# A change to a kernel

A Trainium2 kernel in raw Bass. Each change is traced through the code before it is run; then its result is given, and at the end why.

## The inputs

From the reference program:

~~~python
D_MODEL = 1024
BATCH = 1
SEQ = 256
DEPTH = 2
N_HEADS = 16
HEAD_DIM = D_MODEL // N_HEADS
Q_BLOCK = 128
POOL_WINDOWS = (2, 4, 8, 16)
N_POOL_GROUPS = len(POOL_WINDOWS)
POOL_CH = D_MODEL // N_POOL_GROUPS
N_EXPERTS = 32
N_EXPERT_GROUPS = 4
EXPERTS_PER_GROUP = N_EXPERTS // N_EXPERT_GROUPS
TOPK_GROUPS = 1
TOP_K = 2
D_FF_EXPERT = D_MODEL // 2
EXPERT_BLOCK = 256
N_MIXERS = 2
N_ATTN = (DEPTH + 1) // 2
N_POOL = DEPTH // 2
RMS_EPS = 1e-6
N_EVEN = (DEPTH + 1) // 2
N_ODD = DEPTH // 2
M_WIDTH = D_MODEL // 2
M_HEADS = 4
M_HEAD_DIM = M_WIDTH // M_HEADS
M_CONV = 4
QKV_BLOCK = 4
M_CHUNK = 64
S_WIDTH = D_MODEL // 2
S_GROUP = 16
S_GROUPS = S_WIDTH // S_GROUP
S_STATE = 64
DT_MIN = 1e-3
DT_MAX = 1e-1
IN_EVEN = 2 * M_WIDTH + S_WIDTH
MIX_EVEN = M_WIDTH + S_WIDTH
H_EXPAND = 128
H_HEADS = D_MODEL // H_EXPAND
H_WIDTH = H_HEADS * H_EXPAND
H_CHUNK = 64
IN_ODD = 4 * H_WIDTH
D_FF = -(-8 * D_MODEL // (3 * 256)) * 256
EPS = 1e-6
_drawn_inputs = setup_inputs
def setup_inputs(seed=0):
    out = dict(first_inputs(seed))
    for name, value in second_inputs(seed + 1).items():
        if name != "x":
            out[name + "_2"] = value
    return out
def setup_inputs(seed=0):
    import zlib
    import numpy as np
    out = dict(_drawn_inputs(seed))
    spreads = {}
    factors = {'ab_conv_b_2': 4.808,
     'ab_a_re_2': 200.0,
     'ab_b_glu_2': 27.221,
     'c_lb_raw_2': 7.749,
     'ab_a_im_2': 31.6,
     'ab_log_dt_2': 34.472,
     'ab_b_re_2': 43.696,
     'ab_b_im_2': 43.944,
     'ab_c_re_2': 43.12,
     'ab_c_im_2': 44.504}
    for name, (base, spread) in spreads.items():
        noise = np.random.default_rng([zlib.crc32(name.encode()), seed]).standard_normal(out[name].shape)
        drawn = base * np.exp(spread * noise) if base else spread * noise
        out[name] = __import__('jax').numpy.asarray(drawn.astype(out[name].dtype))
    for name, factor in factors.items():
        out[name] = (out[name] * factor).astype(out[name].dtype)
    return out
~~~

## The kernel

This version passes the check below. Parts that the changes do not touch are left out, as marked.

~~~python
from contextlib import ExitStack
import numpy as np
import concourse.bass as bass
from concourse import mybir
ALU = mybir.AluOpType
ACT = mybir.ActivationFunctionType
F32 = mybir.dt.float32
I32 = mybir.dt.int32
U32 = mybir.dt.uint32
AX = mybir.AxisListType
P = 128
D = 1024
S = 256
TT = S // P
KD = D // P
N_HEADS, HEAD_DIM = 16, 64
# ... lines 17 to 38 left out
def pooling_bands():
    s, t = np.arange(P)[:, None], np.arange(BAND)[None, :]
    bands = []
    for w in WINDOWS:
        inside = (s <= t) & (s > t - w)
        bands.append(inside / np.minimum(t + 1, w) - (s == t))
        bands.append((inside / w - (s == t))[:, :P])
    return np.concatenate(bands, 1)
def shape_constants():
    p = np.arange(P)[:, None]
    c = np.arange(P)[None, :]
    parts = {
        "ident": np.eye(P),
        "chunk_rows": np.arange(P)[:, None] % (P // 4) == np.arange(12),
        "ones": np.ones((P, P)),
        "upto": (p <= c),
        "before": (p < c),
        "mask_ts": np.where(c > p, NEG, 0.0),
        "mask_st": np.where(p > c, NEG, 0.0),
        "iota": np.broadcast_to(c, (P, P)),
        "bands": pooling_bands(),
        "fold": (np.arange(32)[None, :] == p % 32),
        "quads": (np.repeat(np.arange(32), 4)[None, :] == p // 4),
        "half": (np.arange(2)[None, :] == p // 64),
        "odd16": (np.arange(2)[None, :] == (p // 16) % 2),
# ... lines 64 to 69 left out
    return np.concatenate([np.asarray(a, np.float32) for a in parts.values()], 1), where
# ... lines 71 to 78 left out
        self.eng, self.sem, self.n = eng, sem, 0
# ... lines 80 to 95 left out
    def add(self, key, source, k, n, loads=1, slot=None):
# ... lines 97 to 117 left out
def build_program(nc, A, out):
    with ExitStack() as ctx:
        def sb(name, shape, dt=F32):
            return ctx.enter_context(nc.sbuf_tensor(name, shape, dt))
        def sem(name):
            return ctx.enter_context(nc.semaphore(name))
# ... lines 124 to 127 left out
        hT = sb("hT", [P, KD, S])
        arena = sb("arena", [P, 17 * 1024])
# ... lines 130 to 134 left out
        ps = ctx.enter_context(nc.psum_tensor("ps", [P, 8, 512], F32))
        def const(name, rows=P):
            at, n = CONSTANT_AT[name]
            return consts[0:rows, at:at + n]
        ident, ones = const("ident"), const("ones")
        col_at, n = {}, 0
        for name, rows in VECTORS:
            if n % P + rows > P:
                n += P - n % P
            col_at[name] = n
            n += rows
# ... lines 146 to 152 left out
        def carve(start=0, limit=TABLES):
            at = [start]
            def take(*shape, dt=F32):
                n = int(np.prod(shape))
# ... lines 157 to 172 left out
        uses = {"norm": 0, "scaled norm": 0, "turned norm": 0, "normed residual": 0}
# ... lines 174 to 197 left out
        def keep_busy(pe, count, bank):
            for _ in range(count):
                pe.matmul(ps[:, bank, 0:S], const("upto"), consts[:, 0:S], start=True, stop=True, skip_group_check=True)
        loaded = sem("loaded")
# ... lines 202 to 205 left out
        def load_vectors(eng, names):
            for name, rows in names:
# ... lines 208 to 210 left out
                eng.dma_start(vector_rows[at % P:at % P + rows, at // P, :],
                              flat.rearrange("(r n) -> r n", n=P)).then_inc(loaded, 16)
        half = len(VECTORS) // 2
        n_loads = 2 + len(VECTORS) + 4
        def start_sp(sp):
            sp.dma_start(consts[:, :], A["consts"]).then_inc(loaded, 16)
            sp.wait_ge(rows_cleared, 1)
            load_vectors(sp, VECTORS[:half])
            for layer in range(2):
                sp.dma_start(ada_b_by4[:, layer].rearrange("p (n k) -> p n k", k=4),
                             A["ada_b"][layer, 3 * D:5 * D].rearrange("(n p k) -> p n k", p=P, k=4)).then_inc(loaded, 16)
                sp.dma_start(ffn_g_by4[:, layer].rearrange("p (n k) -> p n k", k=4),
                             A["norm_ffn_g"][layer].rearrange("(n p k) -> p n k", p=P, k=4)).then_inc(loaded, 16)
        stream.append(start_sp)
        def start_act(act):
            act.dma_start(x[:, :, :], A["x"][0].rearrange("(t p) d -> p t d", p=P)).then_inc(loaded, 16)
            act.wait_ge(rows_cleared, 1)
            load_vectors(act, VECTORS[half:])
            act.wait_ge(cols_ready, 1)
            act.activation(col("c", 0, 8), col("c", 0, 8), ACT.Silu)
        def start_pe(pe):
            pe.wait_ge(loaded, 16 * n_loads)
            for j in range(3):
                pe.transpose(ps[:, 0, j * P:(j + 1) * P], vector_rows[:, j, :], ident).then_inc(rows_turned, 1)
        def start_dve(dve):
            dve.memset(vector_rows[:, :, :], 0.0).then_inc(rows_cleared, 1)
            dve.wait_ge(rows_turned, 3)
            dve.tensor_copy(cols[:, 0:VECTOR_COLS], ps[:, 0, 0:VECTOR_COLS]).then_inc(cols_ready, 1)
        stage(start_pe, start_act, start_dve)
        take = carve(TABLES, 17 * 1024)
        BT, CT = take(2, 4, P), take(2, 4, P)
        pc = take(5, S_PAIRS)
        turn_c, turn_s, turn_t = take(S_PAIRS), take(S_PAIRS), take(S_PAIRS)
        take = carve(LOW, TABLES)
        cosT, sinT = take(S_PAIRS, S), take(S_PAIRS, S)
        take = carve(LOW)
        pool_row, pool_w, pool_gain = take(D), take(KD, 256), take(D)
        take = carve(14720)
        router, router_bias = take(KD, N_EXPERTS), take(N_EXPERTS)
        router_loaded = sem("router_loaded")
        def s5_parameters():
            take = carve(9216, 11264)
            r16, par = take(8, P), take(5, P)
            take = carve(11904)
            b_in, bb = take(2, S_PAIRS, S_GROUP), take(2, S_PAIRS, S_GROUP)
            b_wide = take(2, 512)
# ... lines 257 to 266 stand in the diff
            def s5_loads(pool):
                pool.dma_start(router.rearrange("p (h k) e -> p h k e", h=2),
                               A["router_w"].rearrange("(h p k) e -> p h k e", h=2, k=4)).then_inc(router_loaded, 16)
                pool.dma_start(router_bias, A["router_bias"].partition_broadcast(P)).then_inc(router_loaded, 16)
                pool.dma_start(a_re, A["ab_a_re_2"][0].rearrange("(r g) n -> r (g n)", g=2)).then_inc(s5_loaded, 16)
                pool.dma_start(a_im, A["ab_a_im_2"][0].rearrange("(r g) n -> r (g n)", g=2)).then_inc(s5_loaded, 16)
                pool.dma_start(ldt[:, 0:2], A["ab_log_dt_2"][0].rearrange("(r g) -> r g", g=2)).then_inc(s5_loaded, 16)
                for n, name in enumerate(("ab_b_re_2", "ab_b_im_2")):
                    pool.dma_start(b_in[:, n, :, :], A[name][0].rearrange("(r g) n p -> (g n) r p", g=2)).then_inc(s5_wide_loaded, 16)
                for n, name in enumerate(("ab_c_re_2", "ab_c_im_2")):
                    pool.dma_start(c_in[:, n, :, :], A[name][0].rearrange("(c g) p n -> (g p) c n", c=4)).then_inc(s5_wide_loaded, 16)
# ... lines 278 to 284 stand in the diff
            TWO_PI = 2 * np.pi
            C1 = 6.28125
            C2 = float(np.float32(np.round((TWO_PI - C1) * 2 ** 20) / 2 ** 20))
            C3 = float(np.float32(TWO_PI - C1 - C2))
            ROUND = 1.5 * 2 ** 23
            PI_DOWN = 3.1415925
            def s5_args(dve):
                v = chain["dve"]
                v(dve.memset(par, 0.0))
                dve.wait_ge(dt_ready, 1)
                v(dve.tensor_copy(dt.rearrange("p (g n) -> p g n", g=2), ldt[:, 2:4].unsqueeze(2).to_broadcast([R, 2, S_STATE])))
                v(dve.tensor_tensor(x1, a_re, dt, ALU.mult))
                v(dve.tensor_tensor(x2, a_im, dt, ALU.mult))
                v(dve.tensor_scalar(x3, x2, 1.0 / TWO_PI, None, ALU.mult))
                v(dve.tensor_scalar(x3, x3, ROUND, None, ALU.add))
                v(dve.tensor_scalar(x3, x3, -ROUND, None, ALU.add))
                for c in (C1, C2, C3):
# ... lines 302 to 308 stand in the diff
                v(dve.tensor_tensor(x1, rowp[0], rowp[1], ALU.mult))
                v(dve.tensor_scalar(x1, x1, -1.0, None, ALU.add))
                v(dve.tensor_tensor(x2, rowp[0], rowp[2], ALU.mult))
                v(dve.tensor_tensor(x3, a_re, a_re, ALU.mult))
                v(dve.tensor_tensor(x4, a_im, a_im, ALU.mult))
                v(dve.tensor_tensor(x3, x3, x4, ALU.add))
                v(dve.reciprocal(dt, x3))
                v(dve.tensor_tensor(x3, x1, a_re, ALU.mult))
                v(dve.tensor_tensor(x4, x2, a_im, ALU.mult))
                v(dve.tensor_tensor(x3, x3, x4, ALU.add))
                v(dve.tensor_tensor(rowp[3], x3, dt, ALU.mult))
# ... lines 320 to 326 stand in the diff
                act.copy(pc[:, 4, :], ps[:, 1, 0:R])
            def s5_second(pool):
                v = chain["pool"]
                pool.wait_ge(s5_wide_loaded, 64)
                shape = [P, R, S_GROUP]
                g_re, g_im = (pc[:, n, :].unsqueeze(2).to_broadcast(shape) for n in (3, 4))
                v(pool.tensor_tensor(bb[:, 0], b_in[:, 0], g_re, ALU.mult))
                v(pool.tensor_tensor(b_tmp, b_in[:, 1], g_im, ALU.mult))
                v(pool.tensor_tensor(bb[:, 0], bb[:, 0], b_tmp, ALU.subtract))
                v(pool.tensor_tensor(bb[:, 1], b_in[:, 1], g_re, ALU.mult))
                v(pool.tensor_tensor(b_tmp, b_in[:, 0], g_im, ALU.mult))
                v(pool.tensor_tensor(bb[:, 1], bb[:, 1], b_tmp, ALU.add))
                for n in range(2):
                    wide = b_wide[:, n, :].rearrange("p (r g c) -> p r g c", r=R, g=2)
                    for g in range(2):
                        v(pool.tensor_scalar(wide[:, :, g, :], bb[:, n], const("half")[:, g:g + 1], None, ALU.mult))
                    wide = c_wide[:, n, :].rearrange("p (c g n) -> p c g n", c=4, g=2)
                    for g in range(2):
                        ins = pool.tensor_scalar(wide[:, :, g, :], c_in[:, n], const("odd16")[:, g:g + 1], 1.0 - 2.0 * n,
                                                ALU.mult, ALU.mult)
                        if n or g:
                            pass
                        v(ins) if not (n and g) else ins.then_inc(wide_ready, 1)
            def s5_matrices(act):
                act.wait_ge(turned, WIDE_TURNED)
                for n in range(2):
# ... lines 353 to 359 stand in the diff
            def s5_pe_wide(pe):
                pe.wait_ge(wide_ready, 1)
                for n in range(2):
                    for c in range(4):
                        pe.transpose(ps[:, 4 + n, c * P:(c + 1) * P], b_wide[:, n, c * P:(c + 1) * P], ident)
                        ins = pe.transpose(ps[:, 6 + n, c * P:(c + 1) * P], c_wide[:, n, c * P:(c + 1) * P], ident)
                ins.then_inc(turned, 1)
            wide_turned_at = (turned, WIDE_TURNED)
            return s5_loads, s5_act, s5_args, s5_first, s5_pe_turn, s5_columns, s5_second, s5_pe_wide, s5_matrices, wide_turned_at
        def s5_tables(pool):
            v = chain["pool"]
            R = S_PAIRS
            half_tmp = hT.rearrange("p k s -> p (k s)").rearrange("p (q s) -> p q s", q=S_PAIRS)
            v(pool.memset(cosT[:, :, 0:1], 1.0))
            v(pool.memset(sinT[:, :, 0:1], 0.0))
            v(pool.tensor_copy(turn_c, pc[:, 1, :]))
            v(pool.tensor_copy(turn_s, pc[:, 2, :]))
            m = 1
            while m < S:
                shape = [P, R, m]
                c, s = (a.unsqueeze(2).to_broadcast(shape) for a in (turn_c, turn_s))
                co, si, tmp = cosT[:, :, 0:m], sinT[:, :, 0:m], half_tmp[:, :, 0:m]
                v(pool.tensor_tensor(tmp, si, s, ALU.mult))
                v(pool.tensor_tensor(cosT[:, :, m:2 * m], co, c, ALU.mult))
                v(pool.tensor_tensor(cosT[:, :, m:2 * m], cosT[:, :, m:2 * m], tmp, ALU.subtract))
                v(pool.tensor_tensor(tmp, co, s, ALU.mult))
                v(pool.tensor_tensor(sinT[:, :, m:2 * m], si, c, ALU.mult))
                v(pool.tensor_tensor(sinT[:, :, m:2 * m], sinT[:, :, m:2 * m], tmp, ALU.add))
                m *= 2
# ... lines 389 to 423 left out
        def condition_dve(dve, layer, third, pair, acc, parts=PARTS):
# ... lines 425 to 428 left out
            for k, half in parts:
                c, cs = col("c", 2 * pair + k), slice(1024 * half, 1024 * half + 1024)
# ... lines 431 to 450 left out
        def condition_turn(pe, count, n0, n1):
            pe.wait_ge(mod_rows_copied, count)
            for j in range(4):
                ins = pe.matmul(ps[:, COND, 12 * j:12 * j + n1 - n0], mod_rows[:, j * P:(j + 1) * P],
                                const("chunk_rows")[:, n0:n1], start=True, stop=True)
            if n1 == 12:
                for j in range(4):
                    ins = pe.matmul(ps[:, COND, 64 + 4 * j:64 + 4 * (j + 1)], mod_rows.rearrange("q (p k) -> q k p", k=4)[:, j, :],
                                    const("chunk_rows")[:, 6:10], start=True, stop=True)
# ... lines 460 to 494 left out
        norm_signals = [sem(f"norm_{n}") for n in ("summed", "meaned", "rooted", "scaled", "turned")]
# ... lines 496 to 500 left out
        class norm_steps:
            def __init__(self, scale_cols=None, shift_cols=None, turn=True, by4=False, x_at=None, bank=4, scaled=True):
                self.scale_cols, self.shift_cols, self.by4, self.x_at, self.bank = scale_cols, shift_cols, by4, x_at, bank
                self.u, self.turns = TT * uses["norm"], 4 * uses["turned norm"]
                self.scaled = TT * uses["scaled norm"]
                uses["norm"] += 1
                uses["turned norm"] += turn
# ... lines 508 to 511 left out
            def turned_to(self, k, t):
                on_dve = k in self.BY_DVE
                at = (self.BY_DVE if on_dve else self.BY_ACT).index(k) * P
                return hT[:, k, t * P:(t + 1) * P], ps[:, self.bank + 2 * t + on_dve, at:at + P]
# ... lines 516 to 597 left out
        def attention():
# ... lines 599 to 602 left out
            queue = iter(BY_DVE)
            for c in range(6):
                ring.add(("attn_in", c), columns(w_in, 512 * c, 512), KD, 512)
                for _ in range(AFTER[c]):
                    add_condition_dve(*next(queue))
                if c == 3:
                    ring.add(("attn_f",), columns(w_in, 3 * D, N_HEADS), KD, N_HEADS)
            for n in range(4, 12):
                add_condition(1, *divmod(n, 4))
            acc = [xn.rearrange("p t d -> p (t d)"), gates.rearrange("p t d -> p (t d)")]
            for c in range(2):
                ring.add(("attn_out", c), columns(w_o, 512 * c, 512), KD, 512)
            stream.append(stream_units(n0, len(ring.units)))
            take = carve(1024)
            qkT = take(16, S)
            v_tok = take(TT, D)
            oT = take(KD, S)
            probs = take(2, 2, S)
            probsT = take(2, 512)
            lf = take(TT, N_HEADS)
            F = take(TT, N_HEADS)
            t1, t2, t3 = take(TT, N_HEADS), take(TT, N_HEADS), take(TT, N_HEADS)
            fbias = take(N_HEADS)
            nFT = take(S)
            mx, top, nb, rs, ri = (take(16, 2) for _ in range(5))
            p_ready, p_taken = sem("attn_proj_ready"), sem("attn_proj_taken")
            bias_loaded = sem("attn_bias_loaded")
            BANKS = 7
            F_TILE, SUM_BANK, TURN_BANK, ROW_BANK = 16, 0, 1, 4
# ... lines 632 to 637 stand in the diff
                before = [m for m in range(n) if bank_of(m) == bank]
                if before:
                    pe.wait_ge(p_taken, before[-1] + 1)
            def gate_sums_pe(pe):
                bank_free(pe, SUM_BANK)
                pe.wait_ge(gate_rows, 1)
                pe.matmul(ps[:, SUM_BANK, 0:16], const("upto"), lf[:, 0, :], start=True, stop=True)
                pe.matmul(ps[:, SUM_BANK, 16:32], ones, lf[:, 0, :], start=True, stop=False)
                pe.matmul(ps[:, SUM_BANK, 16:32], const("upto"), lf[:, 1, :], start=False, stop=True).then_inc(gate_sums, 1)
            def gate_turn_pe(pe):
                pe.wait_ge(gate_rows, 2)
                for t in range(TT):
                    ins = pe.transpose(ps[0:N_HEADS, SUM_BANK, 256 + t * P:256 + (t + 1) * P], F[:, t, :], ident)
                ins.then_inc(gate_sums, 1)
            def values_pe(pe, n, w, t, ks):
                if ks[0] == 0:
                    bank_free(pe, bank_of(n), n)
                for k in ks:
                    ins = pe.matmul(ps[:, bank_of(n), :], hT[:, k, t * P:(t + 1) * P], w[:, k, :],
                                    start=(k == 0), stop=(k == KD - 1))
                if ks[-1] == KD - 1:
                    ins.then_inc(p_ready, 1)
            def proj_pe(pe):
                for c in range(4):
                    w = ring.take(pe, ("attn_in", c))
                    for j in range(4):
                        n = 4 * c + j
                        bank_free(pe, bank_of(n), n)
                        for k in range(KD):
                            ins = pe.matmul(ps[:, bank_of(n), 0:S], w[:, k, j * P:(j + 1) * P], hT[:, k, :],
                                            start=(k == 0), stop=(k == KD - 1))
                        ins.then_inc(p_ready, 1)
                    release(pe, 1 + AFTER[c])
                    if c == 2:
# ... lines 672 to 685 stand in the diff
                w = ring.take(pe, ("attn_in", 5))
                values_pe(pe, 19, w, 0, range(4))
                condition_rows_summed(pe, 8, 2, acc[1], False, True)
                condition_summed(pe)
                values_pe(pe, 19, w, 0, range(4, KD))
                gate_turn_pe(pe)
                condition_turn(pe, 2, 4, 12)
                bank_free(pe, TURN_BANK)
                bank_free(pe, TURN_BANK + 1)
                s5_pe_turn(pe)
                values_pe(pe, 20, w, 1, range(4))
                bank_free(pe, ROW_BANK)
                bank_free(pe, ROW_BANK + 1)
                pe.wait_ge(mod_ready, 2)
                gate_row(pe, 0, 0, ROW_BANK)
                values_pe(pe, 20, w, 1, range(4, KD))
                release(pe, 1 + AFTER[5])
            def proj_dve(dve):
                v = chain["dve"]
                def keys(n):
                    dve.wait_ge(p_ready, n + 1)
                    dve.tensor_copy(qkT[:, n, :], ps[:, bank_of(n), 0:S]).then_inc(p_taken, 1)
                def values(n):
                    c, t = divmod(n - F_TILE - 1, 2)
                    dve.wait_ge(p_ready, n + 1)
                    dve.tensor_copy(v_tok[:, t, c * 512:(c + 1) * 512], ps[:, bank_of(n), :]).then_inc(p_taken, 1)
                def condition_unit(m):
                    condition_dve(dve, *BY_DVE[m], acc[BY_DVE[m][1] == 2])
# ... lines 714 to 719 stand in the diff
                        condition_unit(n // 2)
                    if n == 6:
# ... lines 722 to 730 stand in the diff
                condition_unit(7)
                dve.wait_ge(b, 1)
                v(dve.tensor_scalar(t1, t1, 0.0, None, ALU.min))
                dve.tensor_tensor(lf, t1, t2, ALU.subtract).then_inc(gate_rows, 1)
                values(17)
                dve.wait_ge(acc_summed, 1)
                condition_unit(8)
                values(18)
                dve.wait_ge(gate_sums, 1)
                dve.tensor_copy(F, ps[:, SUM_BANK, 0:32].rearrange("p (t h) -> p t h", t=TT)).then_inc(gate_rows, 1)
                condition_rows(dve, 2)
                condition_unit(9)
                dve.wait_ge(gate_sums, 2)
                dve.tensor_scalar(nFT[0:N_HEADS, :], ps[0:N_HEADS, SUM_BANK, 256:512], -8.0, None, ALU.mult)
                values(19)
                condition_finish(dve, 2, 0, 4, 12)
                condition_unit(10)
                condition_unit(11)
                values(20)
            def proj_act(act):
                act.dma_start(fbias, A["attn_f_bias"].partition_broadcast(P).rearrange("p a h -> p (a h)")).then_inc(bias_loaded, 16)
                s5_act(act)
                act.wait_ge(p_taken, F_TILE + 1)
                act.activation(t3, t2, ACT.Exp).then_inc(a, 1)
                act.wait_ge(a, 1)
                act.activation(t2, t3, ACT.Ln, bias=1.0).then_inc(b, 1)
                s5_columns(act)
                take_gate_row(act, 1, gates[:, 0, :], ROW_BANK)
            stage(proj_pe, proj_act, proj_dve, s5_loads)
            scored, biased, exped, normed = sem("attn_scored"), sem("attn_biased"), sem("attn_exped"), sem("attn_normed")
            turned, copied, mixed, stored = sem("attn_turned"), sem("attn_copied"), sem("attn_mixed"), sem("attn_stored")
            N = 16
            def scores(pe, i):
# ... lines 764 to 767 left out
                for j in range(2):
                    rows = slice(64 * j, 64 * j + 64)
                    bank = ps[:, 2 * (i % 2) + j, :]
                    o = bank[:, 0:keys]
                    pe.matmul(o, qkT[rows, pair, qt * P:(qt + 1) * P], qkT[rows, 8 + pair, 0:keys], start=True, stop=False)
                    h = 2 * pair + j
                    pe.matmul(o, ident[:, h:h + 1].to_broadcast([P, P]), nFT[:, 0:keys], start=False, stop=False)
                    ins = pe.matmul(bank[:, qt * P:keys], ident, const("mask_ts"), start=False, stop=True)
                ins.then_inc(scored, 1)
            def weigh(pe, i):
# ... lines 778 to 785 left out
                ins.then_inc(turned, 1)
            def mix(pe, i):
# ... lines 788 to 791 left out
                for j in range(2):
                    h = 2 * pair + j
                    for kt in range(qt + 1):
                        m = j * (qt + 1) + kt
                        ins = pe.matmul(ps[64 * j:64 * j + 64, 6, 0:P], v_tok[:, kt, h * 64:(h + 1) * 64],
                                        probsT[:, i % 2, m * P:(m + 1) * P], start=(kt == 0), stop=(kt == qt))
# ... lines 798 to 827 left out
            def heads_act(act):
                for i in range(N):
# ... lines 830 to 832 left out
                    if i >= 2:
                        act.wait_ge(turned, i - 1)
# ... lines 835 to 837 left out
            def heads_dve(dve, after):
                v = chain["dve"]
                for i in range(N + 3):
# ... lines 841 to 859 left out
                    if 2 <= i < N + 2:
                        m = i - 2
                        n = 2 * (m // 8 + 1) * P
                        dve.wait_ge(turned, m + 1)
                        if m >= 2:
                            dve.wait_ge(mixed, m - 1)
                        dve.tensor_copy(probsT[:, m % 2, 0:n], ps[:, 4 + m % 2, 0:n]).then_inc(copied, 1)
# ... lines 867 to 873 left out
                for t in range(TT):
                    for c in range(2):
                        half = slice(512 * c, 512 * c + 512)
# ... lines 877 to 888 left out
        quad_w = const("bands")[:, 768:816].rearrange("p (n c e) -> p n c e", n=3, c=4)
        w_if = const("bands")[:, 816:912].rearrange("p (k n) -> p k n", k=12)
        b_if = const("bands")[:, 912:920]
# ... lines 892 to 897 left out
        def experts(layer, lead):
            lead_pe, lead_act, lead_dve, lead_pool, x_at = lead
            norm = norm_steps(gain[:, layer, 1, :], mod[:, layer, 3, :], by4=True, x_at=x_at)
            turns = uses["turned norm"]
            G, H = gain[:, layer, 1, :], mod[:, layer, 3, :]
            rows = ((2, 0, 1, gates[:, 1, :]), (3, 1, 0, pool_row)) if layer == 0 else ((4, 1, 1, gates[:, 1, :]),)
# ... lines 904 to 937 left out
            spare = take(768) if layer == 0 else const("bands")[:, 0:768]
# ... lines 939 to 951 left out
            def gate_rows_pe(pe):
                for count, of, g, _ in rows:
# ... lines 954 to 957 left out
            def gate_rows_act(act):
                for count, _, _, row in rows:
# ... lines 960 to 966 left out
            def route_pe(pe):
                pe.wait_ge(router_loaded, 32)
                wait_h(pe, turns)
                for r in range(2):
                    for g in range(4):
                        ins = pe.matmul(ps[32 * g:32 * g + 32, 0, 0:S], router[:, 4 * r + g, :], hT[:, 4 * r + g, :],
# ... lines 973 to 975 left out
                for t in range(TT):
                    ins = pe.matmul(ps[:, 1, t * 32:(t + 1) * 32], by_part[:, t * P:(t + 1) * P], const("fold"),
# ... lines 978 to 983 left out
                pe.matmul(ps[:, 1, 0:32], const("before"), member[:, 0, :], start=True, stop=True)
                pe.matmul(ps[:, 1, 32:64], ones, member[:, 0, :], start=True, stop=False)
                pe.matmul(ps[:, 1, 32:64], const("before"), member[:, 1, :], start=False, stop=True)
                pe.matmul(ps[:, 1, 64:96], ones, member[:, 0, :], start=True, stop=False)
                pe.matmul(ps[:, 1, 64:96], ones, member[:, 1, :], start=False, stop=True).then_inc(ranked, 1)
            def route_dve(dve):
                v = chain["dve"]
                iota_e = const("iota")[:, 0:N_EXPERTS]
# ... lines 992 to 1011 left out
                v(dve.tensor_tensor(group_mask, const("iota")[:, 0:4].unsqueeze(1).to_broadcast([P, TT, N_GROUPS]),
# ... lines 1013 to 1032 left out
                v(dve.tensor_scalar(far, rank_of, SLOTS - 0.5, float(2 * N_EXPERTS * P), ALU.is_ge, ALU.mult))
                v(dve.scalar_tensor_tensor(out=dest, in0=chosen_f, scalar=float(SLOTS), in1=rank_of, op0=ALU.mult, op1=ALU.add))
# ... lines 1035 to 1044 left out
            def table_dve(dve):
                v = chain["dve"]
                iota_e = const("iota")[:, 0:N_EXPERTS]
                one_block, two_blocks = float(SLOTS), float(2 * SLOTS)
                last = float(P * FIRST_QUADS)
# ... lines 1050 to 1053 left out
                v(dve.tensor_scalar(so_far, so_far, float(QUAD), None, ALU.min))
# ... lines 1055 to 1075 left out
                v(dve.tensor_scalar(lives, lives, -ROUND, float(P), ALU.add, ALU.mult))
                v(dve.tensor_scalar(tmp_e, place, QUAD * (FIRST_QUADS - 1) - 0.5, lives, ALU.is_ge, ALU.mult))
                v(dve.tensor_scalar(at_start, place, QUAD * (WIDE_QUAD + 1) - 0.5, float(P), ALU.is_ge, ALU.mult))
# ... lines 1079 to 1083 left out
                v(dve.scalar_tensor_tensor(out=past_two, in0=tmp_e, scalar=-float(P), in1=wide, op0=ALU.add, op1=ALU.mult))
# ... lines 1085 to 1097 left out
                v(dve.tensor_tensor(ended, const("iota")[:, 0:MORE].unsqueeze(2).to_broadcast(shape),
                                    more_end.unsqueeze(1).to_broadcast(shape), ALU.is_ge))
                v(dve.tensor_reduce(block_expert, ended, AX.X, ALU.add))
                v(dve.tensor_scalar(table[:, 0, :], block_expert, float(N_EXPERTS - 1), None, ALU.min))
                v(dve.tensor_scalar(quad_live, block_expert.rearrange("p (q j) -> p q j", j=QUAD)[:, :, 0],
                                    float(N_EXPERTS), None, ALU.is_lt))
                dve.tensor_scalar(table[:, 1, :], block_expert, float(N_EXPERTS), None, ALU.is_lt).then_inc(table_ready, 1)
# ... lines 1105 to 1109 left out
            free_halves.insert(2 + layer, hT.rearrange("p k s -> p (k s)"))
# ... lines 1111 to 1124 left out
            def load_experts(sp):
                def half(u, j, expert, slot):
# ... lines 1127 to 1129 left out
                    rows = slice((phase % 2) * k * P, (phase % 2 + 1) * k * P)
                    at = slice(expert, expert + 1) if isinstance(expert, int) else bass.ds(expert, 1)
                    source = w[at, rows, :].rearrange("a (p k) n -> p (a k) n", p=P)
# ... lines 1133 to 1215 left out
            def quads_pe(pe):
# ... lines 1217 to 1234 left out
                def up(i, u0, phase, tokens, bank, ready, freed=weights_used, one=None):
                    halves = [w.rearrange("p (k n) -> p k n", k=4) for h in range(2) for w in unit(i, u0 + 2 * phase + h, freed or one or weights_used)]
                    for k in range(4):
                        for j in range(QUAD):
                            c = slice(SLOTS * j, SLOTS * j + SLOTS)
# ... lines 1240 to 1255 left out
                def down(i, phase, tokens, banks, freed=weights_used, one=None):
                    halves = [w.rearrange("p (k n) -> p k n", k=2) for h in range(2) for w in unit(i, 8 + 2 * phase + h, freed or one or weights_used)]
                    for half, bank in enumerate(banks):
                        for k in range(2):
                            for j in range(QUAD):
                                c = slice(SLOTS * j, SLOTS * j + SLOTS)
# ... lines 1262 to 1270 left out
                def combine(b, weights, values, opens=False, freed=weights_used):
                    if opens:
                        pe.wait_ge(gates_taken, rows[-1][0])
# ... lines 1274 to 1375 left out
            def quads_dve(dve):
                shape = [P, TT, P]
                slot = const("iota").unsqueeze(1).to_broadcast(shape)
# ... lines 1379 to 1402 left out
                def next_pick(b):
                    count = 4 + 5 * b
                    step(dve.tensor_scalar(dest, dest, float(-P), None, ALU.add), count + 1)
# ... lines 1406 to 1421 left out
                def take_y(b, to, banks, first_y=False):
                    if first_y:
                        dve.wait_ge(gates_taken, rows[0][0])
# ... lines 1425 to 1476 left out
            def all_pool(pool):
                if lead_pool is not None:
                    lead_pool(pool)
                pool.wait_ge(gates_taken, rows[-1][0])
# ... lines 1481 to 1503 left out
        def add_from_psum(dve):
            for t in range(TT):
                for half in range(2):
                    cols_ = slice(512 * half, 512 * half + 512)
                    ins = dve.tensor_tensor(x[:, t, cols_], x[:, t, cols_], ps[:, 2 * half + t, :], ALU.add)
                ins.then_inc(x_ready, 1)
        def pooling():
# ... lines 1511 to 1513 left out
            def channel(k):
                return hT[:, k, :], ps[:, 4 + k // 2, (k % 2) * S:(k % 2 + 1) * S], scale_cols[:, k:k + 1]
            def pe_(pe):
                keep_busy(pe, 10, 4)
                pe.wait_ge(norm_signals[3], norm.scaled + TT)
                for k in range(KD):
                    o = ps[:, 4 + k // 2, (k % 2) * S:(k % 2 + 1) * S]
                    at = (k // 2) * (BAND + P)
                    first, later = const("bands")[:, at:at + BAND], const("bands")[:, at + BAND:at + BAND + P]
# ... lines 1523 to 1528 left out
                for t in range(TT):
                    for g in range(4):
                        pe.wait_ge(*((pooled_act, 2 * (g // 2) + 2) if g % 2 else (pooled_dve, 2 * (g // 2) + 2)))
                        for k in range(2):
                            ins = pe.matmul(ps[:, 2 * (g // 2) + t, (g % 2) * 256:(g % 2 + 1) * 256],
                                            hT[:, 2 * g + k, t * P:(t + 1) * P], pool_w[:, 2 * g + k, :],
# ... lines 1535 to 1545 left out
            def dve_(dve, after):
# ... lines 1547 to 1553 left out
                for t in range(TT):
                    dve.wait_ge(pool_y, t + 1)
                    for half in range(2):
                        cols_ = slice(512 * half, 512 * half + 512)
# ... lines 1558 to 1590 left out
        residual_signals = [sem(f"residual_{n}") for n in (
            "gain_loaded", "summed", "meaned", "rooted", "scaled", "turned")]
        def load_gain(act, n, gain_row):
            act.dma_start(gates[:, (n + 1) % 2, :], gain_row.partition_broadcast(P)).then_inc(residual_signals[0], 16)
        def residual_norm(ready, n, scale_cols, ahead=None, source=None, between=None):
            gain_loaded, summed, meaned, rooted, scaled, turned = residual_signals
# ... lines 1597 to 1601 left out
            if scale_cols is not None:
                turns = uses["turned norm"]
                uses["turned norm"] += 1
            halves = [slice(512 * half, 512 * half + 512) for half in range(2)]
# ... lines 1606 to 1611 left out
            def turned_to(k, t):
                bank, o = (4 + k // 2, (k % 2) * S) if t == 0 else (4 + k // 2 % 2, (k % 2 + 2 * (k // 4)) * P)
                return hT[:, k, t * P:(t + 1) * P], ps[:, bank, o:o + P]
            def act_tile(act, t):
# ... lines 1616 to 1628 left out
                for k in (2, 3, 6, 7):
                    act.wait_ge(turned, 2 * (u + t) + (1 if t else k // 4 + 1))
                    o, i = turned_to(k, t)
                    act.activation(o, i, ACT.Identity, scale=scale_cols[:, k:k + 1]).then_inc(h_act if t else h_first, 1)
            def dve_tile(dve, t):
# ... lines 1634 to 1658 left out
                for k in (0, 1, 4, 5):
                    dve.wait_ge(turned, 2 * (u + t) + (2 if t else k // 4 + 1))
                    o, i = turned_to(k, t)
                    dve.tensor_scalar(o, i, scale_cols[:, k:k + 1], None, ALU.mult).then_inc(h_dve if t else h_first, 1)
            def pe_tile(pe, t):
# ... lines 1664 to 1669 left out
                for i, k in enumerate((2, 3, 6, 7, 0, 1, 4, 5) if t else range(KD)):
                    _, o = turned_to(k, t)
                    ins = pe.transpose(o, xn[:, t, k * P:(k + 1) * P], ident)
                    if i % 4 == 3:
                        ins.then_inc(turned, 1)
# ... lines 1675 to 1701 left out
        def up_ahead(pe):
            weights = [ring.take(pe, (name, 0)) for name in ("w1", "w3")]
            ring.next -= 2
            for f in range(F_AHEAD):
                for i, w in enumerate(weights):
                    for k in range(KD):
                        pe.matmul(ps[:, NEXT_BANKS[f], i * S:i * S + P], w[:, k, f * P:(f + 1) * P], hT[:, k, 0:P],
                                  start=(k == 0), stop=(k == KD - 1))
        def c_ahead(pe):
            w = ring.take(pe, ("c_in", 2))
            ring.next -= 1
            for j in range(C_AHEAD):
                for k in range(KD):
                    pe.matmul(ps[:, NEXT_BANKS[j], 0:P], w[:, k, j * P:(j + 1) * P], hT[:, k, 0:P],
                              start=(k == 0), stop=(k == KD - 1))
        def feed_forward(layer, scale_cols, ahead=None):
            w1, w3, w2 = A["ffn_w1_2"][layer], A["ffn_w3_2"][layer], A["ffn_w2_2"][layer]
            FT = F_FF // P
            chunks = [(c, min(512, F_FF - c)) for c in range(0, F_FF, 512)]
            rows = [(r, min(4, FT - r)) for r in range(0, FT, 4)]
# ... lines 1722 to 1725 left out
            for r, n in rows:
# ... lines 1727 to 1761 left out
            SUMS += [("w2", i) for i in range(1, len(rows))]
# ... lines 1763 to 1773 left out
            def d_parts(v):
                n = rows[v][1] // 2
# ... lines 1776 to 1792 left out
            def pe_(pe):
                h11, h12, h21, h22 = (hT[:, 4 * a:4 * a + 4, b * P:(b + 1) * P] for a in range(2) for b in range(2))
                a, b = ring.take(pe, ("w1", 0)), ring.take(pe, ("w3", 0))
                for f in range(PLAIN):
                    s0 = P if f < F_AHEAD else 0
                    for i, w in enumerate((a, b)):
                        for k in range(KD):
                            ins = pe.matmul(ps[:, NEXT_BANKS[f], i * S + s0:(i + 1) * S], w[:, k, f * P:(f + 1) * P],
                                            hT[:, k, s0:S], start=(k == 0), stop=(k == KD - 1))
                    ins.then_inc(part_ready, 1)
                pe.drain().then_inc(weights_used, 2)
                def fast_pair(g, w, n, j):
                    s2, s3, s4 = w_parts(g)
                    even, odd = slice(j * P, j * P + P), slice(n // 2 + j * P, n // 2 + j * P + P)
# ... lines 1807 to 1838 left out
                def down(v, w, product):
                    r, n = rows[v]
                    half = n // 2
                    d1, d2, d4 = d_parts(v)
                    for j in range(half):
# ... lines 1844 to 1853 left out
                        last = v == len(rows) - 1 and j == half - 1
# ... lines 1855 to 1857 left out
                for v in range(len(rows) - LAST):
                    w = ring.take(pe, ("w2", rows[v][0]))
# ... lines 1860 to 1867 left out
                for v in range(len(rows) - LAST, len(rows)):
                    units.append((v, ring.take(pe, ("w2", rows[v][0]))))
# ... lines 1870 to 1895 left out
            def dve_(dve):
                v = chain["dve"]
                def sum_h():
                    h11, h12, h21, h22 = (hT[:, 4 * a:4 * a + 4, b * P:(b + 1) * P] for a in range(2) for b in range(2))
# ... lines 1900 to 1903 left out
                def sum_w(g):
# ... lines 1905 to 1911 left out
                    even, odd = slice(j * P, j * P + P), slice(n // 2 + j * P, n // 2 + j * P + P)
# ... lines 1913 to 1943 left out
                def sum_a(i):
                    r, n = rows[i]
                    half = n // 2
                    even, odd, pairs = slice(r, r + half), slice(r + half, r + n), slice(r // 2, r // 2 + half)
# ... lines 1948 to 1952 left out
                def sum_w2(i):
                    r, n = rows[i]
# ... lines 1955 to 1988 left out
                for i in range(1, len(rows)):
# ... lines 1990 to 2001 left out
        def mixer_ab():
# ... lines 2003 to 2018 left out
            t1, t2, t3, b_tok, a_tok, m_tok = (take(TT, 4) for _ in range(6))
# ... lines 2020 to 2028 left out
            mixT = hT
            W = 3 * P
            flat_h = hT.rearrange("p k s -> p (k s)")
# ... lines 2032 to 2047 left out
            bu_ready, bu_taken, x_ready, y_ready, y_taken, g_done, glu_ready, sig_ready = (
                sem("s5_" + n) for n in ("bu_ready", "bu_taken", "x_ready", "y_ready", "y_taken", "gelu_done", "glu_ready",
# ... lines 2050 to 2054 left out
            def all_pe(pe):
# ... lines 2056 to 2061 left out
                def project(w, j, n, ks=range(KD)):
                    o = open_tile(n) if ks[0] == 0 else bank(n)
                    for k in ks:
                        ins = pe.matmul(o[:, 0:S], w[:, k, j * P:(j + 1) * P], hT[:, k, :], start=(k == 0), stop=(k == KD - 1))
                    if k == KD - 1:
                        ins.then_inc(tile_ready, 1)
                def states(c):
# ... lines 2069 to 2071 left out
                    for q in range(4):
                        rows = slice(32 * q, 32 * q + 32)
                        for n in range(2):
                            ins = pe.matmul(ps[:, q, n * S:(n + 1) * S], BT[rows, n, c, :], usT[rows, c, :], start=True, stop=True)
# ... lines 2076 to 2085 left out
                def scores(h):
# ... lines 2087 to 2096 left out
                    pe.matmul(lg[:, 0:P], ident, const("mask_st"), start=False, stop=True)
                    pe.matmul(lg[:, S:W], head, m_rows[:, P:S], start=True, stop=False)
                    pe.matmul(lg[:, S:W], ident, const("mask_st"), start=False, stop=True).then_inc(qk_ready, 1)
# ... lines 2100 to 2155 left out
                pe.matmul(ps[:, 6, 0:4], const("upto"), t1[:, 0, :], start=True, stop=True)
                pe.matmul(ps[:, 6, 4:8], ones, t1[:, 0, :], start=True, stop=False)
                pe.matmul(ps[:, 6, 4:8], const("upto"), t1[:, 1, :], start=False, stop=True).then_inc(gate_part, 1)
# ... lines 2159 to 2197 left out
            def all_act(act):
# ... lines 2199 to 2230 left out
                for h in range(4):
# ... lines 2232 to 2237 left out
                    if h == 0:
                        act.wait_ge(forget_step, FLOOR)
                        act.activation(m_tok, t1, ACT.Exp, scale=-1.0).then_inc(exp_ready, 1)
# ... lines 2241 to 2254 left out
            def all_dve(dve):
# ... lines 2256 to 2301 left out
                def forget():
# ... lines 2303 to 2306 left out
                    v(dve.tensor_scalar(t1, f, 0.0, None, ALU.min))
                def log_forget():
                    dve.wait_ge(ln_ready, 2)
                    dve.tensor_tensor(t1, t1, t2, ALU.subtract).then_inc(forget_step, 1)
# ... lines 2311 to 2320 left out
                def floor():
                    dve.wait_ge(gate_part, M_TURNED)
                    dve.tensor_tensor(t1, b_tok, ps[:, 6, 0:2 * P].rearrange("p (t h) -> p t h", t=TT)[:, :, 0:4],
# ... lines 2324 to 2371 left out
                for n in range(3):
                    shape = [P, 4, 32, 4]
                    ins = dve.tensor_tensor(spread[:, n, :, :].rearrange("p c (n e) -> p c n e", e=4),
                                            const("quads").rearrange("p (a n) -> p a n", a=1).rearrange("p a (n e) -> p a n e", e=4).to_broadcast(shape),
# ... lines 2376 to 2434 left out
        def mixer_c():
# ... lines 2436 to 2465 left out
            def proj_pe(pe):
                n = 0
                for c in UNIT_ORDER:
                    w = ring.take(pe, ("c_in", c))
                    if c in (4, 5):
                        for t in range(TT):
                            wait_bank(pe, n)
                            for k in range(KD):
                                ins = pe.matmul(ps[:, NEXT_BANKS[n % 8], :], hT[:, k, t * P:(t + 1) * P], w[:, k, :],
# ... lines 2475 to 2477 left out
                    else:
                        for j in range(4):
                            wait_bank(pe, n)
                            s0 = P if n < C_AHEAD else 0
                            for k in range(KD):
                                ins = pe.matmul(ps[:, NEXT_BANKS[n % 8], s0:S], w[:, k, j * P:(j + 1) * P], hT[:, k, s0:S],
# ... lines 2484 to 2489 left out
            def proj_act(act):
# ... lines 2491 to 2502 left out
                for half in range(2):
                    hs = slice(4 * half, 4 * half + 4)
# ... lines 2505 to 2576 left out
            mask = const("bits_chunk").bitcast(U32)
# ... lines 2578 to 2581 left out
            def heads_pe(pe):
                def first(h):
# ... lines 2584 to 2591 left out
                    for t in range(TT):
                        cols_ = slice(t * P, t * P + P)
                        ins = pe.matmul(ps[:, 2 + h % 2, cols_], e_state[:, h, cols_], e_intra[:, h, cols_], start=True, stop=True)
                    ins.then_inc(s_ready, 1)
                def update(h):
                    head = slice(h * P, (h + 1) * P)
# ... lines 2598 to 2600 left out
                    for c, (bank, at) in enumerate(((4, 0), (5, 0), (4, P))):
                        rows = slice(64 * (c % 2), 64 * (c % 2) + 64)
                        ins = pe.matmul(ps[:, bank, at:at + P], k_tok[rows, h % 2, c // 2, :], v_tok[rows, c // 2, head],
                                        start=True, stop=True)
                    ins.then_inc(u_ready, 1)
                def output(h):
                    head = slice(h * P, (h + 1) * P)
# ... lines 2608 to 2682 left out
            def heads_dve(dve):
# ... lines 2684 to 2692 left out
                def gated(h):
                    dve.wait_ge(oT_ready, h + 1)
                    dve.tensor_tensor(hT[:, h, :], ps[:, 2 + h % 2, S:2 * S], gT[:, h, :], ALU.mult).then_inc(oT_taken, 1)
# ... lines 2696 to 2726 left out
            project_out("c_out", hT, 2, col("norm_g_2", 48, 8), up_ahead)
# ... lines 2728 to 2782 left out
def kernel(**inputs):
# ... lines 2784 to 2787 left out
    for name in INPUTS:
        a = np.ascontiguousarray(inputs[name])
# ... lines 2790 to 2797 left out
~~~

## The check

Each version is built for the chip and then run in the instruction-level simulator with its race detector on. The run must end, and the outputs must be finite and agree with the reference within bounds. A version can fail by a data race, a semaphore race, a deadlock, NaN or inf, wrong values, a read of memory that it has not written, or a refusal by the build. The simulator fills memory that was never written with NaN and refuses most reads of bytes that still belong to an earlier tile. The race detector takes semaphore waits and drains, with what follows from them, as order. Queue order serves between TensorE's matmuls and transposes, except in the row-tile case below; on another engine it does not order a compute instruction's write after an earlier compute instruction's read, whatever the distance. It also counts as data races, when nothing orders them, two engines on one PSUM bank and 32-partition quadrant, reads included; two matmuls from different row tiles of one tiling mode into one bank and quadrant; and two Pool instructions in which different Q7 cores both read or both write the same 16 partitions, the cores being counted from each operand's start partition. A wait on an engine's compute instruction covers its earlier compute instructions. Most reads of SBUF or PSUM bytes last written under another tensor's name are refused, padding included.

## Change 1, to the kernel above

~~~diff
--- before.py
+++ after.py
@@ -257,10 +257,11 @@
             c_wide = BT.rearrange("p n c s -> p n (c s)")
             c_in = take(2, 4, S_STATE)
             b_tmp = take(S_PAIRS, S_GROUP)
-            (s5_loaded, s5_wide_loaded, dt_ready, args_ready, sc_ready, par_ready, wide_ready, turned) = (
-                sem("s5_" + n) for n in ("loaded", "wide_loaded", "dt_ready", "args_ready", "sc_ready", "par_ready",
+            (s5_loaded, s5_wide_loaded, dt_ready, par_step, sc_ready, wide_ready, turned) = (
+                sem("s5_" + n) for n in ("loaded", "wide_loaded", "dt_ready", "par_step", "sc_ready",
                                          "wide_ready", "turned"))
             PAR_TURNED, WIDE_TURNED = 1, 2
+            ARGS, COMPLETE = 1, 2
             R = S_PAIRS
             a_re, a_im, ldt, dt, x1, x2, x3, x4 = (r16[0:R, n, :] for n in range(8))
             rowp = [par[0:R, n, :] for n in range(5)]
@@ -278,7 +279,7 @@
             def s5_act(act):
                 act.wait_ge(s5_loaded, 48)
                 act.activation(ldt[:, 2:4], ldt[:, 0:2], ACT.Exp).then_inc(dt_ready, 1)
-                act.wait_ge(args_ready, 1)
+                act.wait_ge(par_step, ARGS)
                 act.activation(rowp[0], x1, ACT.Exp)
                 act.activation(rowp[2], x2, ACT.Sin)
                 act.activation(rowp[1], x3, ACT.Sin).then_inc(sc_ready, 1)
@@ -302,7 +303,7 @@
                     v(dve.scalar_tensor_tensor(out=x2, in0=x3, scalar=-c, in1=x2, op0=ALU.mult, op1=ALU.add))
                 v(dve.tensor_scalar(x2, x2, PI_DOWN, -PI_DOWN, ALU.min, ALU.max))
                 v(dve.scalar_tensor_tensor(out=x3, in0=x2, scalar=-1.0, in1=x2, op0=ALU.mult, op1=ALU.max))
-                dve.tensor_scalar(x3, x3, -1.0, float(np.pi / 2), ALU.mult, ALU.add).then_inc(args_ready, 1)
+                dve.tensor_scalar(x3, x3, -1.0, float(np.pi / 2), ALU.mult, ALU.add).then_inc(par_step, 1)
             def s5_first(dve):
                 v = chain["dve"]
                 dve.wait_ge(sc_ready, 1)
@@ -320,7 +321,7 @@
                 v(dve.tensor_tensor(x3, x2, a_re, ALU.mult))
                 v(dve.tensor_tensor(x4, x1, a_im, ALU.mult))
                 v(dve.tensor_tensor(x3, x3, x4, ALU.subtract))
-                dve.tensor_tensor(rowp[4], x3, dt, ALU.mult).then_inc(par_ready, 1)
+                dve.tensor_tensor(rowp[4], x3, dt, ALU.mult).then_inc(par_step, 1)
             def s5_columns(act):
                 act.wait_ge(turned, PAR_TURNED)
                 act.copy(pc[:, 0:4, :], ps[:, 2, :].rearrange("p (n c) -> p n c", n=4)[:, :, 0:R])
@@ -353,7 +354,7 @@
                     act.copy(BT[:, n], ps[:, 4 + n, :].rearrange("p (c n) -> p c n", c=4)).then_inc(s5_copied, 1)
                     act.copy(CT[:, n], ps[:, 6 + n, :].rearrange("p (c n) -> p c n", c=4)).then_inc(s5_copied, 1)
             def s5_pe_turn(pe):
-                pe.wait_ge(par_ready, 1)
+                pe.wait_ge(par_step, COMPLETE)
                 for n in range(5):
                     ins = pe.transpose(ps[:, 2 - n // 4, (n % 4) * P:(n % 4 + 1) * P], par[:, n, :], ident)
                 ins.then_inc(turned, 1)
@@ -632,6 +633,8 @@
             V_BANKS = (3, 6, 3, 6)
             a, b = log_sigmoid_signals
             gate_rows, gate_sums = sem("attn_gate_rows"), sem("attn_gate_sums")
+            f_parts = sem("attn_f_parts")
+            f_part = probsT[:, 1, 256:512]
             def bank_of(n):
                 return n % BANKS if n <= F_TILE else V_BANKS[n - F_TILE - 1]
             def bank_free(pe, bank, n=F_TILE + 1):
@@ -672,14 +675,20 @@
                         condition_rows_summed(pe, 4, 1, acc[0], True, False)
                 w = ring.take(pe, ("attn_f",))
                 bank_free(pe, bank_of(F_TILE), F_TILE)
-                for t in range(TT):
-                    for k in range(KD):
-                        ins = pe.matmul(ps[:, bank_of(F_TILE), t * 16:(t + 1) * 16], hT[:, k, t * P:(t + 1) * P], w[:, k, :],
-                                        start=(k == 0), stop=(k == KD - 1))
-                ins.then_inc(p_ready, 1)
+                for r in range(2):
+                    for g in range(4):
+                        ins = pe.matmul(ps[32 * g:32 * g + N_HEADS, bank_of(F_TILE), 0:S], w[:, 4 * r + g, :],
+                                        hT[:, 4 * r + g, :], start=(r == 0), stop=(r == 1))
+                ins.then_inc(f_parts, 1)
                 release(pe)
                 w = ring.take(pe, ("attn_in", 4))
-                values_pe(pe, 17, w, 0, range(KD))
+                values_pe(pe, 17, w, 0, range(4))
+                pe.wait_ge(f_parts, 2)
+                for t in range(TT):
+                    ins = pe.matmul(ps[:, bank_of(F_TILE), 256 + t * 32:256 + (t + 1) * 32], f_part[:, t * P:(t + 1) * P],
+                                    const("fold"), start=True, stop=True)
+                ins.then_inc(p_ready, 1)
+                values_pe(pe, 17, w, 0, range(4, KD))
                 values_pe(pe, 18, w, 1, range(KD))
                 release(pe, 1 + AFTER[4])
                 gate_sums_pe(pe)
@@ -714,6 +723,7 @@
                 v(dve.memset(spread_one, 0.0))
                 v(dve.memset(spread_one[:, WIDE - 1:WIDE], 1.0))
                 dve.memset(nFT, 0.0)
+                dve.memset(f_part, 0.0)
                 for n in range(16):
                     keys(n)
                     if n % 2 and n < 14:
@@ -722,9 +732,14 @@
                         s5_args(dve)
                     if n == 12:
                         s5_first(dve)
+                dve.wait_ge(f_parts, 1)
+                for g in range(4):
+                    rows = slice(32 * g, 32 * g + N_HEADS)
+                    ins = dve.tensor_copy(f_part[rows, :], ps[rows, bank_of(F_TILE), 0:S])
+                ins.then_inc(f_parts, 1)
                 dve.wait_ge(p_ready, F_TILE + 1)
                 dve.wait_ge(bias_loaded, 16)
-                v(dve.tensor_tensor(t1, ps[:, bank_of(F_TILE), 0:32].rearrange("p (t h) -> p t h", t=TT),
+                v(dve.tensor_tensor(t1, ps[:, bank_of(F_TILE), 256:320].rearrange("p (t h) -> p t h", t=TT)[:, :, 0:N_HEADS],
                                     fbias.unsqueeze(1).to_broadcast([P, TT, N_HEADS]), ALU.add))
                 v(dve.tensor_scalar(t2, t1, -1.0, None, ALU.mult))
                 dve.tensor_tensor(t2, t1, t2, ALU.min).then_inc(p_taken, 1)
~~~

### Trace

1. Hunks in order.
 - Semaphores: `args_ready` and `par_ready` become one `par_step`, with `ARGS, COMPLETE = 1, 2`.
 - `s5_act`: waits `par_step >= 1`.
 - `s5_args`: the last DVE op increments `par_step`.
 - `s5_first`: the last DVE op increments `par_step`.
 - `s5_pe_turn`: waits `par_step >= 2`.
 - Attention: new semaphore `f_parts` and view `f_part = probsT[:, 1, 256:512]`.
 - `proj_pe`: gate logits become four column-tile partial sums in bank 2, columns 0:256. A fold through `const("fold")` into columns 256:320 follows, placed inside tile 17.
 - `proj_dve`: a memset of `f_part`, four PSUM-to-SBUF copies, and a changed read for `t1`.

2. Can `par_step` meet a wait with the wrong increment? The first comes from the end of `s5_args`. ACT waits for 1, runs two Exp/Sin steps on `x1` and `x2`, and finishes with `act.activation(rowp[1], x3, ACT.Sin).then_inc(sc_ready, 1)`. DVE's second increment sits in `s5_first` behind `dve.wait_ge(sc_ready, 1)`. Value 2 therefore cannot exist before ACT's wait passed, and 1 has only one source. PE's wait for 2 needs both, both from DVE and in order. It covers `rowp[3]` and `rowp[4]`, and through `sc_ready` also ACT's rows 0 to 2. The wait `par_step >= COMPLETE` is equivalent to the old one.

3. Where does `f_part` lie, and does anything live there? In attention, `take = carve(1024)` gives, in fp32 columns: qkT 1024–5120, v_tok to 7168, oT to 9216, probs to 10240, probsT 10240–11264. `f_part` starts at 10240 + 512 + 256 = 11008 and ends at 11264. The S5 scratch `carve(9216, 11264)` holds r16 at 9216–10240 and par, 5 × 128 = 640 columns, at 10240–10880. Thus par ends 128 columns below `f_part`. The other S5 buffers start at 11904, and lf starts at 11264. The views are carved from the one tensor `arena`, so no second tensor name arises from them. The constants LOW and TABLES are left out; among the printed ranges nothing else overlaps `f_part`.

4. Partial matmuls. `bank_of(16)` is 16 % 7 = 2. `bank_free(pe, 2, 16)` finds tiles 2 and 9 and waits `p_taken >= 10`, so DVE has taken tile 9. For r=0, g=0..3 the outputs are partitions 0:16, 32:48, 64:80, 96:112 with `start`; r=1 adds k=4..7 with `stop`. The eight k are covered once each. Shapes: stationary [128,16], moving [128,256], output [16,256], 1 KiB of a bank.
 Does a later `start` clear another open group? The Trainium skill, on the PSUM page, gives the zero region as the bank times the quadrants written, and calls groups in different quadrants of one bank independent. Each g has its own quadrant, so r=1 accumulates correctly. Contraction is all 128 rows, so no two different row tiles meet. `route_pe` writes the same 32-step placement with the same loop nest; its flags are left out.

5. The copies. DVE waits `f_parts >= 1`, which only PE's increment on the last partial matmul can supply, since DVE's own comes after. Each copy reads the 16 written rows of its quadrant and writes the same rows of `f_part`; start partitions 0, 32, 64, 96 match on both sides. Fp32 is legal for a VectorE read of PSUM.
 Is the unchained `dve.memset(f_part, 0.0)` ordered before the copies on the same engine? The memset precedes `keys(0)`; keys' `p_taken` increments cover earlier DVE instructions. PE waited for `p_taken >= 10` before the partials, and DVE waits for those partials. That cycle through PE orders memset before copy.
 Rows 16:32 of each quadrant hold zero from the memset, so no NaN enters the fold.

6. During the copies, does PE touch bank 2? PE runs `values_pe(pe, 17, w, 0, range(4))` in `V_BANKS[0]` = 3, after `bank_free(pe, 3, 17)` on tiles 3 and 10, `p_taken >= 11`. Tile 17's accumulation stays open in bank 3 while the fold starts groups in bank 2; the zero region is per bank, so tile 17's sum survives. PE then waits `f_parts >= 2`, carried by the fourth copy, which covers the three before it. The fold writes bank 2 only after that, so no collision with VectorE.

7. Fold arithmetic. For t=0 the stationary is `f_part[:, 0:128]`, the moving is fold [128,32] with 1 where the column equals p % 32. Output token row, column h gets the sum over g of partition 32g+h: the full logit for h < 16, zero for 16..31. t=0 lands in 256:288 and t=1 in 288:320. The second `start` clears bits but not data, so t=0 stays. The read `256:320` split as (t=2, h=32) and cut to `0:N_HEADS` picks the right columns. The result is the former sum in a different fp32 order.

8. Do the `p_ready` counts hold? Sixteen key tiles give 16; the fold gives 17; the end of tile 17 gives 18. DVE waits `F_TILE + 1` = 17 before t1 and `values(17)` waits 18. The split calls range(4) and range(4, 8) open with k=0 and increment only at k=7. Order is kept. `p_taken` still reaches 17 at `t2`, after the chained t1 read, and `bank_free(pe, TURN_BANK + 1)` waits for 17 before the S5 transposes overwrite bank 2.

9. Deadlock: PE now needs `("attn_in", 4)` loaded before DVE can pass the fold. DVE has done condition units 0 to 6 by then; unit 7 comes after the fold. If loading attn_in 4 needed unit 7 consumed, a cycle would form. The pacing of `condition_unit` suggests two units per chunk, but one in the fourth, so attn_in 4 would come before unit 7's load. PE's `release(pe, 1 + AFTER[3])` before the partials cannot depend on unit 7, or the earlier version, with unit 7 after the gate tile, would already stop. AFTER and the ring's slots are left out, so this stays a residual risk. PE's first half of tile 17 needs only `p_taken >= 11`, which keys(10) supplies without the fold.

10. Is `f_part` safe from later writers? `heads_dve` copies into probsT, reaching columns 256:512 of slot 1 only when n = 512, at m >= 9. DVE by then passed `p_ready >= 17`, carried by the fold's last matmul, so PE's reads are done.

11. Weighing. The riskiest new access is the reuse of `probsT[:, 1, 256:512]` beside par with copies over an unchained memset; the address sum and PE's `bank_free` wait of 10 close it. The second is the fold into bank 2 behind VectorE's reads, closed by `pe.wait_ge(f_parts, 2)`. No fault was found in the printed lines; only the unseen ring pacing remains. The forecast is a pass.

Verdict before the run: it passes the check (chance of passing: 87 in 100).

### Result

The version passed the check. It also gave the right result on a Trainium2 chip.

## Why change 1 passed

A near version produced NaN or inf:

~~~text
NonfiniteError: arena has 628 nonfinite elements, 0.23956298828125%
~~~

From that version to this one:

~~~diff
--- before.py
+++ after.py
@@ -635,5 +635,5 @@
             gate_rows, gate_sums = sem("attn_gate_rows"), sem("attn_gate_sums")
             f_parts = sem("attn_f_parts")
-            f_part = probsT[:, 0, 0:S]
+            f_part = probsT[:, 1, 256:512]
             def bank_of(n):
                 return n % BANKS if n <= F_TILE else V_BANKS[n - F_TILE - 1]
~~~

It most easily breaks on the bytes of `f_part`. `carve(9216, 11264)` gives `r16` 9216–10240 and `par` 5 × 128 = 640 columns, 10240–10880. `probsT` is 10240–11264, so the two share columns. `f_part = probsT[:, 1, 256:512]` is 11008–11264, 128 columns above the end of `par`.

The near version's `probsT[:, 0, 0:S]` is 10240–10496: exactly `par[:, 0, :]` and `par[:, 1, :]`. DVE's four copies run after `s5_first` has finished `par`, and PE transposes `par` only later, in `s5_pe_turn`. On rows 0:16 they put partial gate logits where `rowp[0]` (Exp) and `rowp[1]` (the cosine) stood. All of it is ordered by semaphores, so no race arises; the values are simply lost.

`pc[:, 1, :]` then feeds `turn_c` in `s5_tables`, where the cosine is multiplied up by doubling. With entries beyond 1 this likely overflows. The message fits: 628 is 0.23956298828125% of 262144 = 128 × 2048, the size of the last doubling's write, 128 partitions × 16 pairs × 128 columns in `arena`. It names no instruction, so that link is likely.

The deciding rule comes from the code: the columns that another view writes while `par` is live must be disjoint from `par`'s.

The trace in hindsight. Step 3 decided it: its sums, recounted, hold (`par` ends at 10880, `f_part` starts at 11008), and this is the line that the near version breaks. Steps 4 to 8 close the accumulation, fold and counts: `p_taken` 10 and 11, `p_ready` 17 and 18, all recounted. Step 9 rested on left-out lines, `AFTER` and the ring's slots, and "suggests two units per chunk" is a guess; the pass settles that the new wait makes no cycle. Step 3 also left LOW and TABLES open, which the pass settles for this layout.

To carry over. When a change borrows part of a buffer that is idle for the moment, add up the column ranges of every other carve over the same arena, and check which of them is live between the new write and its last read.
